# A change to a kernel

A Trainium2 kernel in Tile. Each change is traced through the code before it is run; then its result is given, and at the end why.

## The inputs

From the reference program:

~~~python
D_MODEL = 1024
BATCH = 1
SEQ = 256
DEPTH = 2
HEAD_DIM = 64
BLOCK = 128
WINDOW = 128
A_Q_HEADS = 8
A_KV_HEADS = 2
A_GROUP = A_Q_HEADS // A_KV_HEADS
B_HEADS = 4
B_V_DIM = 2 * HEAD_DIM
D_FF = 2816
RMS_EPS = 1e-6
NEG_INF = -1e30
A_Q_COLS = A_Q_HEADS * HEAD_DIM
A_KV_COLS = A_KV_HEADS * HEAD_DIM
B_QK_COLS = B_HEADS * 2 * HEAD_DIM
B_V_COLS = B_HEADS * B_V_DIM
IN_COLS = A_Q_COLS + 2 * A_KV_COLS + 2 * B_QK_COLS + B_V_COLS
MIX_WIDTH = A_Q_COLS + B_V_COLS
SPLITS = list(np.cumsum([A_Q_COLS, A_KV_COLS, A_KV_COLS, B_QK_COLS, B_QK_COLS]))
kernel_name = "hybrid_swa_sink_diffattn_alibi_macaron"
_drawn_inputs = setup_inputs
def setup_inputs(seed: int = 0) -> dict:
    key = jax.random.key(seed)
    ks = jax.random.split(key, 24)
    f32 = jnp.float32
    def nrm(k, shape, scale):
        return jax.random.normal(k, shape, f32) * scale
    def gain(k, shape):
        return 1.0 + 0.02 * jax.random.normal(k, shape, f32)
    return {
        "x": jax.random.normal(ks[0], (BATCH, SEQ, D_MODEL), f32),
        "ffn1_norm": gain(ks[1], (DEPTH, D_MODEL)),
        "ffn1_w_gate": nrm(ks[2], (DEPTH, D_MODEL, D_FF), D_MODEL ** -0.5),
        "ffn1_w_up": nrm(ks[3], (DEPTH, D_MODEL, D_FF), D_MODEL ** -0.5),
        "ffn1_w_down": nrm(ks[4], (DEPTH, D_FF, D_MODEL), D_FF ** -0.5),
        "mix_norm": gain(ks[5], (DEPTH, D_MODEL)),
        "w_in": nrm(ks[6], (DEPTH, D_MODEL, IN_COLS), D_MODEL ** -0.5),
        "sink": nrm(ks[7], (DEPTH, A_Q_HEADS), 0.5),
        "lam_q1": nrm(ks[8], (DEPTH, HEAD_DIM), 0.1),
        "lam_k1": nrm(ks[9], (DEPTH, HEAD_DIM), 0.1),
        "lam_q2": nrm(ks[10], (DEPTH, HEAD_DIM), 0.1),
        "lam_k2": nrm(ks[11], (DEPTH, HEAD_DIM), 0.1),
        "diff_subln": gain(ks[12], (DEPTH, B_V_DIM)),
        "w_out": nrm(ks[13], (DEPTH, MIX_WIDTH, D_MODEL), MIX_WIDTH ** -0.5),
        "ffn2_norm": gain(ks[14], (DEPTH, D_MODEL)),
        "ffn2_w_gate": nrm(ks[15], (DEPTH, D_MODEL, D_FF), D_MODEL ** -0.5),
        "ffn2_w_up": nrm(ks[16], (DEPTH, D_MODEL, D_FF), D_MODEL ** -0.5),
        "ffn2_w_down": nrm(ks[17], (DEPTH, D_FF, D_MODEL), D_FF ** -0.5),
        "final_norm": gain(ks[18], (D_MODEL,)),
    }
def setup_inputs(seed=0):
    import zlib
    import numpy as np
    out = dict(_drawn_inputs(seed))
    spreads = {}
    factors = {'ffn1_norm': 4.012,
     'sink': 47.0,
     'lam_q1': 2.725,
     'diff_subln': 18.475,
     'ffn2_norm': 5.64,
     'final_norm': 8.422,
     'lam_k2': 4.095}
    for name, (base, spread) in spreads.items():
        noise = np.random.default_rng([zlib.crc32(name.encode()), seed]).standard_normal(out[name].shape)
        drawn = base * np.exp(spread * noise) if base else spread * noise
        out[name] = __import__('jax').numpy.asarray(drawn.astype(out[name].dtype))
    for name, factor in factors.items():
        out[name] = (out[name] * factor).astype(out[name].dtype)
    return out
~~~

## The kernel

This version passes the check below. Lines that stand in the diff are not repeated here, as marked.

~~~python
import math
from contextlib import ExitStack
import concourse.bass as bass
import concourse.tile as tile
from concourse import mybir
from concourse.masks import make_identity
from concourse._compat import with_exitstack
F32 = mybir.dt.float32
F32R = mybir.dt.float32r
AF = mybir.ActivationFunctionType
ALU = mybir.AluOpType
P = 128
D = 1024
S = 256
DEPTH = 2
# ... lines 16 to 21 stand in the diff
BIG = 1e33
LOOK = 2
N_RAW, N_HI, N_LO = 3, 3, 3
N_S4 = 18
@with_exitstack
def trunk(ctx: ExitStack, tc: tile.TileContext, x, n1, g1, u1, d1, nm, w_in, sink,
          lq1, lk1, lq2, lk2, subln, w_out, n2, g2, u2, d2, nf, out):
    nc = tc.nc
    pe, act, dve, pool, sp = nc.tensor, nc.scalar, nc.vector, nc.gpsimd, nc.sync
    const = ctx.enter_context(tc.tile_pool(name="const", bufs=1))
    wp = ctx.enter_context(tc.tile_pool(name="wp", bufs=1))
    s4 = ctx.enter_context(tc.tile_pool(name="s4", bufs=N_S4))
    tp = ctx.enter_context(tc.tile_pool(name="tp", bufs=1))
    ps = ctx.enter_context(tc.tile_pool(name="ps", bufs=1, space=bass.MemoryType.PSUM))
    uid = [0]
    def nm_(s):
        uid[0] += 1
        return f"{s}_{uid[0]}"
    def bank():
        return ps.tile([P, 512], F32, tag="ps", bufs=8, name=nm_("ps"))
    def halves(b):
        return b.rearrange("p (a n) -> p a n", a=2)
    def blk(dt=F32R):
        return s4.tile([P, 2, 512], dt, tag="s4", name=nm_("s4"))
    def tmp(tag="tmp", bufs=5, shape=(P, 2, 256), dt=F32):
        return tp.tile(list(shape), dt, tag=tag, bufs=bufs, name=nm_(tag))
    f = lambda t: t.bitcast(F32)
    specs = []
    loaded = {}
    paired = set()
    pooled = set()
    fine = {2, 3}
    def rows(w, c0, n, k0=0, kn=None):
        kn = (w.shape[0] // P if kn is None else kn)
        return w[k0 * P:(k0 + kn) * P, c0:c0 + n].rearrange("(k p) n -> p k n", p=P)
    def plain(w, c0, n, k0=0, kn=None):
        src = rows(w, c0, n, k0, kn)
        kn = src.shape[1]
        return (kn, n, lambda t: [(t, src)])
    def emit_load(i):
        kn, n, moves = specs[i]
        raw = wp.tile([P, kn, n], F32, tag="raw", bufs=N_RAW, name=nm_("raw"))
        hi = wp.tile([P, kn, n], F32R, tag="whi", bufs=N_HI, name=nm_("whi"))
        lo = wp.tile([P, kn, n], F32R, tag="wlo", bufs=N_LO, name=nm_("wlo"))
        loaded[i] = (hi, lo)
        cuts = [0, kn // 2, kn] if i > 1 and (i not in fine or kn < 4) else [kn * j // 4 for j in range(5)]
        for dst, src in moves(raw):
            if i > 1:
                sp.dma_start(dst, src)
            else:
                for a, b in zip(cuts, cuts[1:]):
                    sp.dma_start(dst[:, a:b], src[:, a:b])
                    yield
        for a, b in zip(cuts, cuts[1:]):
            if n == D:
                views = [(t[0][:, a:b, c:c + 512], t[1][:, a:b, c:c + 512], t[2][:, a:b, c:c + 512])
                         for t in [(raw, hi, lo)] for c in (0, 512)]
            elif i not in paired:
                views = [(raw[:, a:b], hi[:, a:b], lo[:, a:b])]
            else:
                views = [(raw.rearrange("p k (s c d) -> p c k s d", s=2, c=2)[:, c, a:b],
                          hi.rearrange("p k (c s d) -> p c k s d", s=2, c=2)[:, c, a:b],
                          lo.rearrange("p k (c s d) -> p c k s d", s=2, c=2)[:, c, a:b]) for c in range(2)]
            for r_, h_, l_ in views:
                act.copy(h_, r_)
                eng = pool if i in pooled and a in cuts[2:] else dve
                eng.tensor_tensor(l_, r_, f(h_), op=ALU.subtract)
            if i < 2:
                yield
    nxt = [0, 0]
    def weights():
        i = nxt[0]
        nxt[0] += 1
        while i > 1 and nxt[1] <= min(i + LOOK, len(specs) - 1):
            for _ in emit_load(nxt[1]):
                pass
# ... lines 98 to 116 stand in the diff
            specs.append(plain(wi, c0, 256))
        specs.append(plain(wi, KA, 256))
        for c in range(2):
            def qa_moves(t, c=c, wi=wi):
                return [(t[:, :, h * P:(h + 1) * P], rows(wi, QA + h * 256 + c * P, P)) for h in range(2)]
            paired.add(len(specs))
            specs.append((KC, 256, qa_moves))
        for k0 in (0, 4):
            specs.append(plain(wi, VB, 512, k0, 4))
        pooled.update(range(mixed + 4, len(specs)))
        wo = w_out[l]
        for k0 in (4, 6):
            specs.append(plain(wo, 0, D, k0, 2))
        for k0 in (0, 2):
            def o_moves(t, k0=k0, wo=wo):
                return [(t[g * 64:g * 64 + 64], wo[g * 256 + k0 * 64:g * 256 + (k0 + 2) * 64].rearrange("(k p) n -> p k n", p=64))
# ... lines 133 to 190 stand in the diff
    ones = const.tile([P, P], F32, name="ones")
    pool.memset(ones, 1.0)
    mhalf = const.tile([P, 8], F32, name="mhalf")
    pool.memset(mhalf, -0.5)
    gcol = const.tile([P, NG], F32, name="gcol")
    gsl = bank()
    pe.transpose(gsl[:, 0:16], grow1, ident[:16, :16])
# ... lines 198 to 214 stand in the diff
    distA = const.tile([P, 2, S], F32, name="distA")
    qscA = const.tile([P, 4], F32, name="qscA")
    qscB = const.tile([P, 4], F32, name="qscB")
    snk = const.tile([P, DEPTH, 4, 2, 2], F32, name="snk")
    snk_in = const.tile([P, DEPTH * 8], F32, name="snk_in")
    nsnk = const.tile([P, DEPTH, 4, 2, 2], F32, name="nsnk")
    lin = const.tile([P, 4, DEPTH * 64], F32, name="lin")
    lsum = const.tile([P, 2, DEPTH], F32, name="lsum")
    lpr = const.tile([P, 2, DEPTH * 64], F32, name="lpr")
    nlam = const.tile([P, DEPTH], F32, name="nlam")
    gsub = const.tile([P, DEPTH], F32, name="gsub")
    slopeA = [2.0 ** -(h + 1) for h in range(8)]
    slopeB = [2.0 ** -(2 * (h + 1)) for h in range(4)]
    lam_init = [0.8 - 0.6 * math.exp(-0.3 * l) for l in range(DEPTH)]
    def attention_constants():
        for i, g in enumerate((nm, n2)):
            pool.dma_start(grow[i * 16:(i + 1) * 16], g.rearrange("l (k p) -> (l k) p", p=P))
        pool.dma_start(grow[32:34], subln)
        gsl = bank()
        pe.transpose(gsl[:, 0:NG - 16], grow, ident[:NG - 16, :NG - 16])
        dve.tensor_copy(gcol[:, 16:NG], gsl[:, 0:NG - 16])
        pool.iota(dist_i, pattern=[[P, 2], [-1, S]], base=0, channel_multiplier=1)
        dflat = distB.rearrange("p a b -> p (a b)")
        aflat = distA.rearrange("p a b -> p (a b)")
        dve.tensor_copy(aflat, dist_i)
        dve.scalar_tensor_tensor(dflat, in0=aflat, scalar=-1.0, in1=aflat, op0=ALU.mult, op1=ALU.max)
        dve.tensor_scalar(aflat, dflat, 128.5, BIG, op0=ALU.is_gt, op1=ALU.mult)
        dve.tensor_tensor(aflat, aflat, dflat, op=ALU.add)
        for c in range(4):
            pool.memset(qscA[0:64, c:c + 1], -0.125 / slopeA[c])
            pool.memset(qscA[64:128, c:c + 1], -0.125 / slopeA[c + 4])
            pool.memset(qscB[:, c:c + 1], -0.125 / slopeB[c])
        pool.dma_start(snk_in, sink.rearrange("l h -> (l h)").partition_broadcast(P))
        sv = snk_in.rearrange("p (l s c) -> p l c s", l=DEPTH, s=2)
        for t in range(2):
            for l in range(DEPTH):
                pool.tensor_copy(snk[:, l, :, t, :], sv[:, l])
        pool.tensor_scalar(nsnk.rearrange("p a b c d -> p (a b c d)"), snk.rearrange("p a b c d -> p (a b c d)"),
                           -1.0, 0.0, op0=ALU.mult, op1=ALU.add)
        for i, a in enumerate((lq1, lk1, lq2, lk2)):
            pool.dma_start(lin[:, i], a.rearrange("l d -> (l d)").partition_broadcast(P))
    def make_lam():
        for i in range(2):
            pool.tensor_tensor(lpr[:, i], lin[:, 2 * i], lin[:, 2 * i + 1], op=ALU.mult)
        dve.tensor_reduce(lsum.rearrange("p a b -> p (a b)"),
                          lpr.rearrange("p a (l d) -> p (a l) d", l=DEPTH), axis=mybir.AxisListType.X, op=ALU.add)
        lex = const.tile([P, 2, DEPTH], F32, name="lex")
        act.activation(lex, lsum, AF.Exp)
        dve.tensor_tensor(nlam, lex[:, 1], lex[:, 0], op=ALU.subtract)
# ... lines 264 to 284 stand in the diff
    def bc(r, n=2):
        return r.unsqueeze(1).to_broadcast([P, n, S])
    KALL = [(k, k) for k in range(KC)]
    def narrow(acc, w, j, xs, kcs, first, last):
        hi, lo = w
        for i, (wk, xk) in enumerate(kcs):
            wh = hi[:, wk, j * P:(j + 1) * P]
            wl = lo[:, wk, j * P:(j + 1) * P]
            xv = xs[xk // 2][:, xk % 2]
# ... lines 294 to 367 stand in the diff
        den_a = tmp("den_a", 1, (P, 4, 4))
        def k_finish(t, n, names):
            kt = blk()
            split(kt[:, :n], t[:, :n])
            for i in range(n):
                kbs[names[i]] = kt[:, i]
        def rmul(sl):
            t = tmp()
            dve.tensor_tensor(t, sl, bc(norm.R), op=ALU.mult)
            return t
        def q_finish(sl, sc):
            t = tmp()
            q = tp.tile([P, 2, 512], F32R, tag="q", bufs=3, name=nm_("q"))
            for i in range(2):
                dve.scalar_tensor_tensor(t[:, i], in0=sl[:, i], scalar=sc[i], in1=norm.R, op0=ALU.mult, op1=ALU.mult)
            split(q, t)
            return [q[:, 0], q[:, 1]]
        def scores(q, kb, dist, slopes, init, den):
            sl = [bank(), bank()]
            for t in range(2):
                qh, ql = slice(t * P, (t + 1) * P), slice(S + t * P, S + (t + 1) * P)
                kh, kl = slice(0, S), slice(S, 512)
                for i, (qc, kc) in enumerate(((qh, kh), (ql, kh), (qh, kl))):
                    for a in range(2):
                        pp = slice(a * 64, a * 64 + 64)
                        pe.matmul(sl[a][:, t * S:(t + 1) * S], lhsT=q[pp, qc], rhs=kb[pp, kc],
                                  start=i == 0 and t == 0, stop=i == 2 and t == 1)
            e = blk(F32)
            negm = tmp("negm", 4, (P, 4))
            for t in range(2):
                for a in range(2):
                    n = 2 * t + a
                    c = slice(a * 256, a * 256 + 256)
                    dve.tensor_tensor_reduce(out=e[:, t, c], in0=sl[a][:, t * S:(t + 1) * S], in1=dist[:, t], scale=slopes[a],
                                             scalar=init[n], op0=ALU.add, op1=ALU.min, accum_out=negm[:, n:n + 1])
                    act.activation(e[:, t, c], e[:, t, c], AF.Exp, scale=-1.0, bias=negm[:, n:n + 1],
                                   accum_out=den[:, n:n + 1])
            return e, negm
        def soft_b(h, q):
            den = den_b[:, h]
            e, _ = scores(q, kbs["b", h], distB, [slopeB[h]] * 2, [3e38] * 4, den)
            d2 = den.rearrange("p (t a) -> p a t", a=2)
            r = tmp("rc", 4, (P, 2))
            dve.reciprocal(r, d2[:, 1])
            dve.scalar_tensor_tensor(r, in0=r, scalar=nlam[:, l:l + 1], in1=d2[:, 0], op0=ALU.mult, op1=ALU.mult)
            for t in range(2):
                dve.scalar_tensor_tensor(e[:, t, 0:256], in0=e[:, t, 256:512], scalar=r[:, t:t + 1],
                                         in1=e[:, t, 0:256], op0=ALU.mult, op1=ALU.add)
            return e
        def soft_a(c, q):
            ns = nsnk[:, l, c].rearrange("p t s -> p (t s)")
            den = den_a[:, c]
            e, negm = scores(q, kbs["a"], distA, [slopeA[c], slopeA[c + 4]], [ns[:, n:n + 1] for n in range(4)], den)
            es = tmp("es", 4, (P, 4))
            dve.tensor_tensor(es, negm, snk[:, l, c].rearrange("p t s -> p (t s)"), op=ALU.add)
# ... lines 423 to 429 stand in the diff
        q1 = q_finish(ngroup(norm, weights()), [qscB[:, 2:3], qscB[:, 3:4]])
        a_b = [soft_b(0, q0[0]), soft_b(1, q0[1])]
        tkv = rmul(ngroup(norm, weights()))
        k_finish(tkv, 1, ["a"])
        a_b += [soft_b(2, q1[0]), soft_b(3, q1[1])]
        qA0 = q_finish(ngroup(norm, weights()), [qscA[:, 0:1], qscA[:, 1:2]])
        vsl = halves(bank())
        vA = tmp("vA", 1, (P, 2, P))
        for kc in range(2):
            pe.transpose(vsl[:, kc, 0:P], tkv[:, 1, kc * P:(kc + 1) * P], ident)
        act.copy(vA, vsl[:, :, 0:P])
        qA1 = q_finish(ngroup(norm, weights()), [qscA[:, 2:3], qscA[:, 3:4]])
        p_a = [soft_a(0, qA0[0]), soft_a(1, qA0[1])]
        def keys_first(pick):
            out_ = blk(F32)
            for kc in range(2):
                tsl = bank()
                for i in range(4):
                    pe.transpose(tsl[:, i * P:(i + 1) * P], pick(kc, i), ident)
                (act.copy if kc == 0 else dve.tensor_copy)(out_[:, kc], tsl)
            return out_
        def keys_first_b(hp):
            return keys_first(lambda kc, i: a_b[2 * hp + i // 2][:, i % 2, kc * P:(kc + 1) * P])
        def keys_first_a(c):
            return keys_first(lambda kc, i: p_a[c][:, i % 2, (i // 2) * 256 + kc * P:(i // 2) * 256 + (kc + 1) * P])
        aT = [keys_first_b(0)]
        vB = tp.tile([P, 2, 512], F32, tag="v", bufs=1, name=nm_("v"))
        vsl = [bank() for _ in range(2)]
        for k0 in (0, 4):
            hi, lo = weights()
            for k in range(4):
                kk = k0 + k
                xv = norm.xs[kk // 2][:, kk % 2]
                for t in range(2):
                    xh, xl = xv[:, t * P:(t + 1) * P], xv[:, S + t * P:S + (t + 1) * P]
                    pe.matmul(vsl[t], lhsT=xh, rhs=hi[:, k], start=kk == 0, stop=False)
                    pe.matmul(vsl[t], lhsT=xl, rhs=hi[:, k], start=False, stop=False)
                    pe.matmul(vsl[t], lhsT=xh, rhs=lo[:, k], start=False, stop=kk == KC - 1)
            if k0 == 0:
                p_a += [soft_a(2, qA1[0]), soft_a(3, qA1[1])]
                aT.append(keys_first_b(1))
                pT = [keys_first_a(0)]
        for t in range(2):
            act.activation(vB[:, t], vsl[t], AF.Copy, scale=norm.r[:, t:t + 1])
        for c in range(1, 4):
            pT.append(keys_first_a(c))
        oT = [blk() for _ in range(4)]
        osl = [bank() for _ in range(2)]
        for t in range(2):
            for h in range(HB):
                for kc in range(2):
                    c0 = (h % 2) * 256 + t * P
                    pe.matmul(osl[t][:, h * P:(h + 1) * P], lhsT=aT[h // 2][:, kc, c0:c0 + P],
                              rhs=vB[:, kc, h * P:(h + 1) * P], start=kc == 0, stop=kc == 1)
        oa = [bank() for _ in range(2)]
        for t in range(2):
            for c in range(4):
                for a in range(2):
                    for kc in range(2):
                        c0 = a * 256 + t * P
                        pe.matmul(oa[t][:, c * P + a * 64:c * P + a * 64 + 64], lhsT=pT[c][:, kc, c0:c0 + P],
                                  rhs=vA[:, kc, a * 64:a * 64 + 64], start=kc == 0, stop=kc == 1)
        ss = tmp("ss", 1, (P, 2, HB))
        for h in range(HB):
            for t in range(2):
                j_ = tmp("junk", 2, (P, P))
                act.activation(j_, osl[t][:, h * P:(h + 1) * P], AF.Square, accum_out=ss[:, t, h:h + 1])
        d1 = den_b.rearrange("p h (t a) -> p a t h", a=2)[:, 0]
        dd = tmp("dd", 1, (P, 2, HB))
        dve.scalar_tensor_tensor(dd, in0=d1, scalar=EPS, in1=d1, op0=ALU.mult, op1=ALU.mult)
        dve.scalar_tensor_tensor(ss, in0=ss, scalar=1.0 / P, in1=dd, op0=ALU.mult, op1=ALU.add)
        rb = tmp("rb", 1, (P, 2, HB))
        pool.tensor_tensor(rb.rearrange("p t h -> p (t h)"), ss.rearrange("p t h -> p (t h)"), mhalf, op=ALU.pow)
        on = blk(F32)
        for t in range(2):
            dve.tensor_tensor(on[:, t].rearrange("p (h d) -> p h d", h=HB), osl[t].rearrange("p (h d) -> p h d", h=HB),
                              rb[:, t].unsqueeze(2).to_broadcast([P, HB, P]), op=ALU.mult)
        ra = tmp("ra", 1, (P, 4, 4))
        dve.reciprocal(ra, den_a)
        oan = blk(F32)
        for t in range(2):
            dve.tensor_tensor(oan[:, t].rearrange("p (c a d) -> p c a d", c=4, a=2),
                              oa[t].rearrange("p (c a d) -> p c a d", c=4, a=2),
                              ra[:, :, 2 * t:2 * t + 2].unsqueeze(3).to_broadcast([P, 4, 2, 64]), op=ALU.mult)
        def turned(o):
            tsl = [bank(), bank()]
            for c in range(4):
                for t in range(2):
                    pe.transpose(tsl[c // 2][:, (c % 2) * 256 + t * P:(c % 2) * 256 + (t + 1) * P],
                                 o[:, t, c * P:(c + 1) * P], ident)
            return [halves(b) for b in tsl]
        for hp, src in enumerate(turned(on)):
            dst = oT[2 + hp]
# ... lines 523 to 620 stand in the diff
_OUTS = [((1, S, D), "float32")]
def kernel(**inputs):
    import numpy as _np
    import concourse.bacc as _bacc
    import concourse.tile as _tile
    from concourse import mybir as _mybir
    from concourse.bass_utils import run_bass_kernel_spmd as _run
    nc = _bacc.Bacc("TRN2", target_bir_lowering=False, num_devices=1)
    arrays, args = {}, []
    for name in _INS:
        a = _np.ascontiguousarray(inputs[name])
        arrays[f"in_{name}_dram"] = a
        args.append(nc.dram_tensor(f"in_{name}_dram", a.shape, _mybir.dt.from_np(a.dtype), kind="ExternalInput").ap())
    for i, (shape, dtype) in enumerate(_OUTS):
        dt = _mybir.dt.from_np(_np.dtype(dtype))
        args.append(nc.dram_tensor(f"out_{i}_dram", shape, dt, kind="ExternalOutput").ap())
    with _tile.TileContext(nc, schedule_with_timeline_sim=True) as tc:
        trunk(tc, *args)
    r = _run(nc, [arrays], core_ids=[0])
    got = tuple(r.results[0][f"out_{i}_dram"] for i in range(len(_OUTS)))
    return got[0]
~~~

## The check

Each version is built for the chip and then run in the instruction-level simulator with its race detector on. The run must end, and the outputs must be finite and agree with the reference within bounds. A version can fail by a data race, a semaphore race, a deadlock, NaN or inf, wrong values, a read of memory that it has not written, or a refusal by the build. The simulator fills memory that was never written with NaN and refuses most reads of bytes that still belong to an earlier tile. Tile gives a tile its slot at its first write; tiles of one tag take their slots in the order in which the code first writes them, while other ready work may be reordered; a deadlock over slots is found when the kernel is built.

## Change 1, to the kernel above

~~~diff
--- before.py
+++ after.py
@@ -16,6 +16,7 @@
 FF = 2816
 KC = D // P
 FC = FF // P
+NGRP = FF // 512
 HB = 4
 EPS = 1e-6
 QA, KA, VA, QB, KB, VB = 0, 512, 640, 768, 1280, 1792
@@ -98,19 +99,21 @@
             nxt[1] += 1
         return loaded.pop(i)
     for l in range(DEPTH):
-        def ffn_specs(wg, wu, wd, last):
-            for b in range(FC // 2):
-                specs.append(plain(wg[l], b * 256, 256))
-                specs.append(plain(wu[l], b * 256, 256))
-            if not last:
-                for j in range(4):
-                    for k0 in (0, 8, 16):
-                        specs.append(plain(wd[l], j * 256, 256, k0, min(8, FC - k0)))
-            else:
-                for j in range(2):
-                    for k0 in range(0, FC, 4):
-                        specs.append(plain(wd[l], j * 512, 512, k0, min(4, FC - k0)))
-        ffn_specs(g1, u1, d1, False)
+        def ffn_specs(wg, wu, wd):
+            down = lambda g, h: plain(wd[l], h * 512, 512, 4 * g, 4)
+            for k0 in (0, 4):
+                specs.extend(plain(w[l], 0, 512, k0, 4) for w in (wg, wu))
+            for g in range(1, NGRP):
+                specs.extend(plain(w[l], g * 512, 512, k0, 4) for w in (wg, wu) for k0 in (0, 4))
+                specs.extend(down(g - 1, h) for h in range(2))
+            for k0 in (0, 4):
+                def gu_moves(t, k0=k0, ws=(wg[l], wu[l])):
+                    return [(t[:, :, h * 256:h * 256 + 256], rows(w, FF - 256, 256, k0, 4)) for h, w in enumerate(ws)]
+                specs.append((4, 512, gu_moves))
+            specs.append(down(NGRP - 1, 0))
+            specs.append(plain(wd[l], 0, D, 4 * NGRP, 2))
+            specs.append(down(NGRP - 1, 1))
+        ffn_specs(g1, u1, d1)
         wi = w_in[l]
         mixed = len(specs)
         for c0 in (KB, KB + 256, QB, QB + 256):
@@ -133,58 +136,51 @@
                         for g in range(2)]
             specs.append((2, D, o_moves))
         fine.update(range(mixed + 2, len(specs)))
-        ffn_specs(g2, u2, d2, l == DEPTH - 1)
-    xt = const.tile([P, KC, S], F32, name="xt")
+        ffn_specs(g2, u2, d2)
+    xk = const.tile([P, 2, D], F32, name="xk")
     class Norm:
         def __init__(self, g0):
             self.g0, self.xs = g0, []
-            self.acc = tmp("acc", 2, (P, S))
-        def pair(self, j, spare_act=False):
+            self.ss = tmp("nss", 2, (P, 2, 4))
+        def squares(self, t, c, n):
+            j_ = tmp("junk", 2, (P, 512))
+            self.last = act.activation(j_[:, :n], xk[:, t, c:c + n], AF.Square, accum_out=self.ss[:, t, c // 256:c // 256 + 1])
+        def pair(self, j):
+            sl = halves(bank())
+            for i in range(2):
+                for t in range(2):
+                    pe.transpose(sl[:, i, t * P:(t + 1) * P], xk[:, t, (2 * j + i) * P:(2 * j + i + 1) * P], ident)
             xs = blk()
             for i in range(2):
                 g = gcol[:, self.g0 + 2 * j + i:self.g0 + 2 * j + i + 1]
-                act.activation(xs[:, i, 0:S], xt[:, 2 * j + i], AF.Identity, scale=g)
-                dve.scalar_tensor_tensor(xs[:, i, S:512], in0=xt[:, 2 * j + i], scalar=g, in1=f(xs[:, i, 0:S]),
+                act.activation(xs[:, i, 0:S], sl[:, i], AF.Identity, scale=g)
+                dve.scalar_tensor_tensor(xs[:, i, S:512], in0=sl[:, i], scalar=g, in1=f(xs[:, i, 0:S]),
                                          op0=ALU.mult, op1=ALU.subtract)
             self.xs.append(xs)
-            sq = tmp("sq", 2)
-            if spare_act:
-                pool.tensor_tensor(sq, xt[:, 2 * j:2 * j + 2], xt[:, 2 * j:2 * j + 2], op=ALU.mult)
-            else:
-                act.activation(sq, xt[:, 2 * j:2 * j + 2], AF.Square)
-            eng = dve if j == 3 else pool
-            if j == 0:
-                eng.tensor_tensor(self.acc, sq[:, 0], sq[:, 1], op=ALU.add)
-            else:
-                eng.tensor_tensor(sq[:, 0], sq[:, 0], sq[:, 1], op=ALU.add)
-                self.last = (self.last if j == 3 else None, eng.tensor_tensor(self.acc, self.acc, sq[:, 0], op=ALU.add))[j < 3]
-        def stats(self, sl):
-            for t in range(2):
-                pe.matmul(sl[:, t:t + 1], lhsT=self.acc[:, t * P:(t + 1) * P], rhs=ones[:, 0:1], start=True, stop=True)
+        def stats(self, n=512):
             ms = tmp("ms", 2, (P, 2))
-            dve.tensor_scalar(ms, sl[:, 0:2], 1.0 / D, EPS, op0=ALU.mult, op1=ALU.add)
+            dve.tensor_reduce(ms, self.ss.rearrange("p t (h q) -> p t h q", q=n // 256)[:, :, :, 0],
+                              axis=mybir.AxisListType.X, op=ALU.add)
+            dve.tensor_scalar(ms, ms, 1.0 / D, EPS, op0=ALU.mult, op1=ALU.add)
             self.r = tmp("r", 2, (P, 2))
             pool.tensor_tensor(self.r, ms, mhalf[:, 0:2], op=ALU.pow)
+            self.hr = tmp("hr", 2, (P, 2))
+            dve.tensor_scalar_mul(self.hr, self.r, 0.5)
+        def spread(self, sl):
             dg = tmp("dg", 1, (P, S))
             for t in range(2):
                 dve.tensor_scalar_mul(dg[:, t * P:(t + 1) * P], ident, self.r[:, t:t + 1])
-            pe.matmul(sl[:, S:512], lhsT=ones, rhs=dg, start=True, stop=True)
-            self.R = tmp("R", 2, (P, S))
-            act.copy(self.R, sl[:, S:512])
-            self.hR = tmp("hR", 2, (P, S))
-            act.mul(self.hR, sl[:, S:512], 0.5)
-            self.hr = tmp("hr", 2, (P, 2))
-            dve.tensor_scalar_mul(self.hr, self.r, 0.5)
+            pe.matmul(sl[:, 0:S], lhsT=ones, rhs=dg, start=True, stop=True)
+            self.R = tmp("R", 1, (P, S))
+            act.copy(self.R, sl[:, 0:S])
     NG = 6 * KC + 2
     grow1 = const.tile([16, P], F32, name="grow1")
     ident = const.tile([P, P], F32, name="ident")
     make_identity(nc, ident)
     pool.dma_start(grow1, n1.rearrange("l (k p) -> (l k) p", p=P))
-    xin = [blk(F32) for _ in range(2)]
-    xin = [xin[j // 2][:, j % 2].rearrange("p (t d) -> p t d", t=2) for j in range(4)]
     early = [emit_load(0), emit_load(1)]
     for j in range(4):
-        sp.dma_start(xin[j], x[0].rearrange("(t p) d -> p t d", p=P)[:, :, j * 256:(j + 1) * 256])
+        sp.dma_start(xk[:, :, j * 256:(j + 1) * 256], x[0].rearrange("(t p) d -> p t d", p=P)[:, :, j * 256:(j + 1) * 256])
         for e in early:
             next(e)
     nxt[1] = 2
@@ -198,17 +194,15 @@
     dve.tensor_copy(gcol[:, 0:16], gsl[:, 0:16])
     norm = Norm(0)
     def take_x(k):
-        for j in ((0, 1), (2, 3), (), ())[k]:
-            take_pair(j)
-    def take_pair(j):
-        sl = halves(bank())
-        for i in range(2):
+        if k < 2:
+            for j in (2 * k, 2 * k + 1):
+                norm.pair(j)
+                for e in early:
+                    next(e)
+        else:
             for t in range(2):
-                pe.transpose(sl[:, i, t * P:(t + 1) * P], xin[j][:, t, i * P:(i + 1) * P], ident)
-        (dve.tensor_copy if j % 2 else act.copy)(xt[:, 2 * j:2 * j + 2], sl)
-        norm.pair(j, j < 3)
-        for e in early:
-            next(e)
+                for h in range(2):
+                    norm.squares(t, h * 512, 512)
     grow = const.tile([NG - 16, P], F32, name="grow")
     dist_i = const.tile([P, 512], mybir.dt.int32, name="dist_i")
     distB = const.tile([P, 2, S], F32, name="distB")
@@ -264,21 +258,15 @@
         for l in range(DEPTH):
             dve.tensor_scalar_add(nlam[:, l:l + 1], nlam[:, l:l + 1], -lam_init[l])
             dve.tensor_scalar_mul(gsub[:, l:l + 1], gcol[:, 48 + l:49 + l], 1.0 - lam_init[l])
-    def wide(acc, w, j, xs, kcs, first, last):
+    def tokens(accs, xs, w, k0, ks=range(4), first=0, last=KC - 1, tc=None):
         hi, lo = w
-        for i, (wk, xk) in enumerate(kcs):
-            wh = hi[:, wk, j * P:(j + 1) * P]
-            wl = lo[:, wk, j * P:(j + 1) * P]
-            xv = xs[xk // 2][:, xk % 2]
-            pe.matmul(acc, lhsT=wh, rhs=xv, start=first and i == 0, stop=False)
-            pe.matmul(acc[:, 0:S], lhsT=wl, rhs=xv[:, 0:S], start=False, stop=last and i == len(kcs) - 1)
-    def both(sl, n=2):
-        c = tmp()
-        t = tmp()
-        for i in range(n):
-            act.copy(c[:, i], sl[i][:, S:512])
-            dve.tensor_tensor(t[:, i], sl[i][:, 0:S], c[:, i], op=ALU.add)
-        return t
+        for k, t in (tc or [(k, t) for k in ks for t in range(2)]):
+            kk = k0 + k
+            xv = xs[kk // 2][:, kk % 2]
+            xh, xl = xv[:, t * P:(t + 1) * P], xv[:, S + t * P:S + (t + 1) * P]
+            pe.matmul(accs[t], lhsT=xh, rhs=hi[:, k], start=kk == first, stop=False)
+            pe.matmul(accs[t], lhsT=xl, rhs=hi[:, k], start=False, stop=False)
+            pe.matmul(accs[t], lhsT=xh, rhs=lo[:, k], start=False, stop=kk == (last if isinstance(last, int) else last[t]))
     def split(dst, src, scale=None):
         act.copy(dst[:, :, 0:S], src)
         dve.tensor_tensor(dst[:, :, S:512], src, f(dst[:, :, 0:S]), op=ALU.subtract)
@@ -294,74 +282,110 @@
             pe.matmul(acc, lhsT=wh, rhs=xv[:, 0:S], start=first and i == 0 and j == 0, stop=False)
             pe.matmul(acc, lhsT=wh, rhs=xv[:, S:512], start=False, stop=False)
             pe.matmul(acc, lhsT=wl, rhs=xv[:, 0:S], start=False, stop=last and i == len(kcs) - 1 and j == 1)
-    def first_groups(norm, ws, mm=None, before=None):
-        if mm is None:
-            mm, sls = wide, [[bank(), bank()] for _ in ws]
-        else:
-            sls = [halves(bank()) for _ in ws]
+    def first_groups(norm, ws):
+        sls = [halves(bank()) for _ in ws]
         for k in range(0, KC, 2):
-            if before is not None:
-                before(k // 2)
+            if k == 4:
+                norm.late()
             for w, sl in zip(ws, sls):
                 for j in range(2):
-                    mm(sl[j] if mm is wide else sl[:, j], w, j, norm.xs, KALL[k:k + 2], k == 0, k == KC - 2)
-        norm.stats(bank())
+                    narrow(sl[:, j], w, j, norm.xs, KALL[k:k + 2], k == 0, k == KC - 2)
+        norm.spread(bank())
         return sls
-    def group(norm, w):
-        sl = [bank(), bank()]
-        for j in range(2):
-            wide(sl[j], w, j, norm.xs, KALL, True, True)
-        return sl
     def ngroup(norm, w):
         sl = halves(bank())
         for j in range(2):
             narrow(sl[:, j], w, j, norm.xs, KALL, True, True)
         return sl
-    def ffn_up(norm, aside=None, before=None):
-        hT = []
-        def finish(gs, us):
-            g = both(gs)
-            dve.tensor_tensor(g, g, bc(norm.R), op=ALU.mult)
-            act.activation(g, g, AF.Silu)
-            u = both(us)
-            dve.tensor_tensor(u, u, g, op=ALU.mult)
-            h = blk()
-            split(h, u)
-            hT.append(h)
-        for b in range(FC // 2):
-            if b == 0:
-                wg = weights()
-                wu = weights()
-                gs, us = first_groups(norm, (wg, wu), before=before)
-            else:
-                gs = group(norm, weights())
-                us = group(norm, weights())
-            finish(gs, us)
-            if b == 3 and aside is not None:
+    class Residual:
+        def __init__(self, nxt, accs):
+            self.nxt, self.accs = nxt, accs
+        def add(self, h, t):
+            xv = xk[:, t, h * 512:(h + 1) * 512]
+            dve.tensor_tensor(xv, xv, self.accs[h][t], op=ALU.add)
+            self.nxt.squares(t, h * 512, 512)
+        def turn(self, h):
+            for j in (2 * h, 2 * h + 1):
+                self.nxt.pair(j)
+    def ffn(norm, aside=None, before=None, final=False):
+        def gate(acc, t):
+            g = tmp().rearrange("p a n -> p (a n)")
+            n = acc.shape[1]
+            act.activation(g[:, :n], acc, AF.Silu, scale=norm.r[:, t:t + 1])
+            return g[:, :n]
+        def up(h, acc, g, t):
+            n = acc.shape[1]
+            dve.scalar_tensor_tensor(h[:, t, :n], in0=acc, scalar=norm.hr[:, t:t + 1], in1=g, op0=ALU.mult, op1=ALU.mult)
+        def hidden(gs, us):
+            h = blk(F32)
+            for t in range(2):
+                up(h, us[t], gate(gs[t], t), t)
+            return h
+        def turn(hs, n):
+            out_ = []
+            for i in range(n):
+                sl = halves(bank())
+                for c in range(2):
+                    for t in range(2):
+                        pe.transpose(sl[:, c, t * P:(t + 1) * P], hs[:, t, (2 * i + c) * P:(2 * i + c + 1) * P], ident)
+                hb = blk()
+                split(hb, sl)
+                out_.append(hb)
+            return out_
+        accs = [[bank(), bank()] for _ in range(2)]
+        def down(hT, g, h, w):
+            tokens(accs[h], [None] * (2 * g) + hT, w, 4 * g, last=(FC - 1, 4 * (NGRP - 1) - 1) if final and h else FC - 1)
+        gs, us = [bank(), bank()], [bank(), bank()]
+        for k0 in (0, 4):
+            if before is not None:
+                before(k0 // 4)
+            elif k0 == 4:
+                norm.late()
+            for sl in (gs, us):
+                tokens(sl, norm.xs, weights(), k0)
+        if before is not None:
+            before(2)
+            norm.stats()
+        h = hidden(gs, us)
+        for g in range(1, NGRP):
+            hT = turn(h, 2)
+            gs, us = [bank(), bank()], [bank(), bank()]
+            for sl in (gs, us):
+                for k0 in (0, 4):
+                    tokens(sl, norm.xs, weights(), k0)
+            h = hidden(gs, us)
+            for hh in range(2):
+                down(hT, g - 1, hh, weights())
+            if g == 2 and aside is not None:
                 with tc.issue_after(norm.last.ins):
                     aside()
-        return hT
-    def ffn_down(norm, hT, nxt_norm):
-        for j in range(4):
-            sl = [bank(), bank()] if j < 3 else halves(bank())
-            for k0 in (0, 8, 16):
-                w = weights()
-                n = min(8, FC - k0)
-                for i in range(2):
-                    ks = [(k, k0 + k) for k in range(n)]
-                    if j < 3:
-                        wide(sl[i], w, i, hT, ks, k0 == 0, k0 == 16)
-                    else:
-                        narrow(sl[:, i], w, i, hT, ks, k0 == 0, k0 == 16)
-            if j < 3:
-                t = both(sl)
-                dve.tensor_tensor(t, t, bc(norm.hR), op=ALU.mult)
-            else:
-                t = tmp()
-                dve.tensor_tensor(t, sl, bc(norm.hR), op=ALU.mult)
-            xj = xt[:, 2 * j:2 * j + 2]
-            dve.tensor_tensor(xj, xj, t, op=ALU.add)
-            nxt_norm.pair(j)
+        hT = turn(h, 2)
+        gu = [bank(), bank()]
+        for k0 in (0, 4):
+            tokens(gu, norm.xs, weights(), k0)
+        h = hidden([b[:, 0:256] for b in gu], [b[:, 256:512] for b in gu])
+        down(hT, NGRP - 1, 0, weights())
+        hE = [None] * (2 * NGRP) + turn(h, 1)
+        wE = [t.rearrange("p k (h n) -> p h k n", h=2) for t in weights()]
+        def end(h, tc=None, acc=None, c=0):
+            tokens(accs[h] if acc is None else [acc, acc], hE, [t[:, h, :, c:c + 512 if acc is None else c + 256] for t in wE],
+                   4 * NGRP, range(2), 0, FC - 1, tc)
+        return accs, hT, end, weights
+    def ffn_close(parts, nxt):
+        accs, hT, end, w = parts
+        res = Residual(nxt, accs)
+        end(0, [(k, t) for t in range(2) for k in range(2)])
+        for t in range(2):
+            res.add(0, t)
+        tokens(accs[1], [None] * (2 * (NGRP - 1)) + hT, w(), 4 * (NGRP - 1), first=0, last=FC - 1)
+        res.turn(0)
+        end(1, [(k, t) for t in range(2) for k in range(2)])
+        for t in range(2):
+            res.add(1, t)
+        def late():
+            res.turn(1)
+            nxt.stats()
+        nxt.late = late
     def mix(l, norm, nxt_norm):
         kbs = {}
         den_b = tmp("den_b", 1, (P, HB, 4))
@@ -423,7 +447,7 @@
             act.activation(es, es, AF.Exp)
             dve.tensor_tensor(den, den, es, op=ALU.add)
             return e
-        s0, s1 = first_groups(norm, (weights(), weights()), narrow)
+        s0, s1 = first_groups(norm, (weights(), weights()))
         k_finish(rmul(s0), 2, [("b", 0), ("b", 1)])
         k_finish(rmul(s1), 2, [("b", 2), ("b", 3)])
         q0 = q_finish(ngroup(norm, weights()), [qscB[:, 0:1], qscB[:, 1:2]])
@@ -523,98 +547,87 @@
             act.activation(dst[:, :, 0:S], src, AF.Copy, scale=gsub[:, l:l + 1])
             dve.scalar_tensor_tensor(dst[:, :, S:512], in0=src, scalar=gsub[:, l:l + 1], in1=f(dst[:, :, 0:S]),
                                      op0=ALU.mult, op1=ALU.subtract)
-        pj = [halves(bank()) for _ in range(4)]
-        def out_part(k0, first, last):
-            hi, lo = [t.rearrange("p k (j n) -> p k j n", j=4) for t in weights()]
-            for j in range(4):
-                for i in range(2):
-                    narrow(pj[j][:, i], (hi[:, :, j], lo[:, :, j]), i, oT, [(k, k0 + k) for k in range(2)], first, last)
-                if last:
-                    xj = xt[:, 2 * j:2 * j + 2]
-                    dve.tensor_tensor(xj, xj, pj[j], op=ALU.add)
-                    nxt_norm.pair(j)
-        out_part(4, True, False)
+        accs = [[bank(), bank()] for _ in range(2)]
+        res = Residual(nxt_norm, accs)
+        def out_part(w, k0, h, tc=None):
+            tokens(accs[h], oT, [t.rearrange("p k (h n) -> p h k n", h=2)[:, h] for t in w], k0, range(2), 4, 3, tc)
+        w = weights()
+        for h in range(2):
+            out_part(w, 4, h)
         for cp, src in enumerate(turned(oan)):
             split(oT[cp], src)
-        out_part(6, False, False)
-        out_part(0, False, False)
-        out_part(2, False, True)
-    xk = []
-    def tokens_first():
-        for t in range(2):
-            xk.append(blk(F32))
-            sl = [bank(), bank()]
-            for c in range(KC):
-                pe.transpose(sl[c // 4][:, (c % 4) * P:(c % 4 + 1) * P], xt[:, c, t * P:(t + 1) * P], ident)
-            act.copy(xk[t][:, 0], sl[0])
-            dve.tensor_copy(xk[t][:, 1], sl[1])
-        gf = blk(F32)
-        sp.dma_start(gf.rearrange("p a n -> p (a n)"), nf.partition_broadcast(P))
-        xk.append(gf)
+        w = weights()
+        for h in range(2):
+            out_part(w, 6, h)
+        ws = [weights(), weights()]
+        by_tokens = [(k, t) for t in range(2) for k in range(2)]
+        out_part(ws[0], 0, 0)
+        out_part(ws[1], 2, 0, by_tokens)
+        for t in range(2):
+            res.add(0, t)
+        out_part(ws[0], 0, 1)
+        res.turn(0)
+        out_part(ws[1], 2, 1, by_tokens)
+        for t in range(2):
+            res.add(1, t)
+        def late():
+            res.turn(1)
+            nxt_norm.stats()
+        nxt_norm.late = late
+    fss = const.tile([P, 2, 4], F32, name="fss")
+    gf = []
+    def final_gain():
+        gf.append(blk(F32))
+        sp.dma_start(gf[0].rearrange("p a n -> p (a n)"), nf.partition_broadcast(P))
+        pool.memset(fss, 0.0)
     for l in range(DEPTH):
-        hT = ffn_up(norm, attention_constants, take_x) if l == 0 else ffn_up(norm)
+        final = l == DEPTH - 1
+        parts = ffn(norm, attention_constants, take_x) if l == 0 else ffn(norm)
         norm_m = Norm(16 + l * 8)
-        ffn_down(norm, hT, norm_m)
+        ffn_close(parts, norm_m)
         if l == 0:
             make_lam()
         norm2 = Norm(32 + l * 8)
         mix(l, norm_m, norm2)
-        hT = ffn_up(norm2, tokens_first if l == DEPTH - 1 else None)
-        if l < DEPTH - 1:
+        parts = ffn(norm2, final_gain if final else None, final=final)
+        if not final:
             norm = Norm((l + 1) * 8)
-            ffn_down(norm2, hT, norm)
-    ss = tmp("fss", 1, (P, 2, 4))
-    def close(t, j, c0, n, acc):
-        xv = xk[t][:, j, c0:c0 + n]
-        dve.scalar_tensor_tensor(xv, in0=acc, scalar=norm2.hr[:, t:t + 1], in1=xv, op0=ALU.mult, op1=ALU.add)
+            ffn_close(parts, norm)
+    def close(t, c0, n, acc):
+        xv = xk[:, t, c0:c0 + n]
+        dve.tensor_tensor(xv, acc, xv, op=ALU.add)
         jk = tmp().rearrange("p a n -> p (a n)")
-        i = 2 * j + c0 // 256
-        act.activation(jk[:, :n], xv, AF.Square, accum_out=ss[:, t, i:i + 1])
-        if n == 512:
-            pool.memset(ss[:, t, i + 1:i + 2], 0.0)
-        if j == 0:
-            pool.tensor_tensor(xv, xv, xk[2][:, 0], op=ALU.mult)
+        act.activation(jk[:, :n], xv, AF.Square, accum_out=fss[:, t, c0 // 256:c0 // 256 + 1])
+        if c0 == 0:
+            pool.tensor_tensor(xv, xv, gf[0][:, 0], op=ALU.mult)
     def finish(t):
         rf = tmp("rf", 2, (P, 1))
-        dve.tensor_reduce(rf, ss[:, t], axis=mybir.AxisListType.X, op=ALU.add)
+        dve.tensor_reduce(rf, fss[:, t], axis=mybir.AxisListType.X, op=ALU.add)
         dve.tensor_scalar(rf, rf, 1.0 / D, EPS, op0=ALU.mult, op1=ALU.add)
         pool.tensor_tensor(rf, rf, mhalf[:, 0:1], op=ALU.pow)
         ob = blk(F32)
-        act.mul(ob[:, 0], xk[t][:, 0], rf)
-        dve.scalar_tensor_tensor(ob[:, 1], in0=xk[t][:, 1], scalar=rf, in1=xk[2][:, 1], op0=ALU.mult, op1=ALU.mult)
+        act.mul(ob[:, 0], xk[:, t, 0:512], rf)
+        dve.scalar_tensor_tensor(ob[:, 1], in0=xk[:, t, 512:D], scalar=rf, in1=gf[0][:, 1], op0=ALU.mult, op1=ALU.mult)
         for j in range(2):
             sp.dma_start(out[0, t * P:(t + 1) * P, j * 512:(j + 1) * 512], ob[:, j])
-    for j in range(2):
-        flat = bank()
-        if j == 0:
-            accs = [[(0, 512, flat)], [(0, 512, bank())]]
-        else:
-            accs = [[(0, 512, flat)], [(0, 256, bank()[:, 0:256]), (256, 512, bank()[:, 0:256])]]
-        k0 = 0
-        for tiles in ([1, 1, 1, 3] if j == 1 else [1] * 6):
-            ws = [weights() for _ in range(tiles)]
-            n = min(4 * tiles, FC - k0)
-            ks = range(k0, k0 + n)
-            if k0 + n < FC:
-                order = [(kk, t, h) for kk in ks for t in range(2) for h in range(len(accs[t]))]
-            elif j == 0:
-                order = [(kk, t, h) for t in range(2) for h in range(len(accs[t])) for kk in ks]
-            else:
-                order = [(kk, 0, 0) for kk in ks] + [(kk, 1, h) for kk in ks[:-4] for h in range(2)]
-                order += [(kk, 1, h) for h in range(2) for kk in ks[-4:]]
-            for kk, t, h in order:
-                a, b, acc = accs[t][h]
-                hi, lo = [w[:, (kk - k0) % 4] for w in ws[(kk - k0) // 4]]
-                hv = hT[kk // 2][:, kk % 2]
-                hh, hl = hv[:, t * P:(t + 1) * P], hv[:, S + t * P:S + (t + 1) * P]
-                pe.matmul(acc, lhsT=hh, rhs=hi[:, a:b], start=kk == 0, stop=False)
-                pe.matmul(acc, lhsT=hl, rhs=hi[:, a:b], start=False, stop=False)
-                pe.matmul(acc, lhsT=hh, rhs=lo[:, a:b], start=False, stop=kk == FC - 1)
-                if kk == FC - 1:
-                    close(t, j, a, b - a, acc)
-                    if j == 1 and b == 512:
-                        finish(t)
-            k0 += n
+    accs, hT, end, w = parts
+    end(0, [(k, t) for t in range(2) for k in range(2)])
+    for t in range(2):
+        close(t, 0, 512, accs[0][t])
+    dve.tensor_tensor(xk[:, 1, 512:D], xk[:, 1, 512:D], accs[1][1], op=ALU.add)
+    hT = [None] * (2 * (NGRP - 1)) + hT
+    w = w()
+    tokens(accs[1], hT, w, 4 * (NGRP - 1), last=FC - 1, tc=[(k, 0) for k in range(4)])
+    end(1, [(k, 0) for k in range(2)])
+    close(0, 512, 512, accs[1][0])
+    finish(0)
+    for c in (0, 256):
+        acc = bank()[:, 0:256]
+        cols = [t[:, :, c:c + 256] for t in w]
+        tokens([None, acc], hT, cols, 4 * (NGRP - 1), first=4 * (NGRP - 1), last=FC - 1, tc=[(k, 1) for k in range(4)])
+        end(1, [(k, 1) for k in range(2)], acc, c)
+        close(1, 512 + c, 256, acc)
+    finish(1)
 _INS = ["x", "ffn1_norm", "ffn1_w_gate", "ffn1_w_up", "ffn1_w_down", "mix_norm", "w_in", "sink",
         "lam_q1", "lam_k1", "lam_q2", "lam_k2", "diff_subln", "w_out",
         "ffn2_norm", "ffn2_w_gate", "ffn2_w_up", "ffn2_w_down", "final_norm"]
~~~

### Trace

**Step 1. Hunks in order.**
- `NGRP = FF // 512` = 5, with FC = 22 and KC = 8.
- `ffn_specs`: the load order and shapes change. Specs 0 and 1 become [P, 4, 512] (tags raw, whi, wlo).
- `xt` gives way to `xk` [P, 2, D]. `Norm` gains `squares`, a `pair` that transposes from `xk` into a bank, `stats` and `spread`. `xin` goes, and x is loaded straight into `xk`.
- `take_x` runs pairs and `early` steps for k = 0 and 1, and squares for k = 2.
- `wide` and `both` go. `tokens` comes, with accumulators `accs[t]`, one per bank.
- `first_groups`, `Residual`, `ffn` and `ffn_close` use up to 8 banks and call `late`.
- The output projection uses four banks in `accs`.
- The tail: `fss`, `gf`, `close`, `finish` and split accumulators for t = 1.

**Step 2. Do the specs and `weights()` calls agree in order?** The specs give wg k0=0, wu k0=0, wg k0=4, wu k0=4. The code loops k0 outside and `(gs, us)` inside, which agrees. For g = 1 to 4 both sides give gate 0, gate 4, up 0, up 4, then down(g-1, 0) and down(g-1, 1). At the end: two `gu_moves`, down(4, 0), the [P, 2, D] spec, down(4, 1). The code calls `weights()` twice for `gu`, once in `down(hT, NGRP - 1, 0, weights())`, once for `wE`, and later `w()`. The orders agree.

**Step 3. PSUM banks in `ffn`.** The first trip holds gs and us (4), and the pair banks are drained by `act.activation` and the subtraction. `accs` (4) is first written by `down` for g = 1, after `hidden` has read gs and us. On a middle trip `accs` holds 4, `turn` takes 2 that `split` drains, then gs and us take 4. The demand peaks at 8, and each drain depends only on earlier work. In `ffn_close`, `res.turn(0)` takes banks after `hE` is done. No cycle shows.

**Step 4. Accumulation flags.** Each `accs[h][t]` is its own bank, so a `start` there clears no other group's bits, the hazard the Trainium skill's PSUM page describes. FFN: start at kk = 0, stop at 21. In the last layer `accs[1][1]` stops at 15, is added into `xk`, and kk 16 to 21 restart in fresh banks with `first=4 * (NGRP - 1)` = 16. Projection: kk runs 4, 5, 6, 7, 0 to 3, with first=4 and last=3. In `gu`, gate and up share one accumulator 512 wide, so one start covers both.

**Step 5. Statistics columns.** `squares(t, h * 512, 512)` writes ss columns 0 and 2. `stats()` with n=512 uses q = 2 and takes index 0, hence columns 0 and 2. Both are written. `fss` is zeroed in `final_gain`, then columns 0, 2 and (for t = 1) 3 are filled. `hr` = 0.5·r enters in `up`, so the half residual is kept. These places are sound.

**Step 6. Are the first two weight tiles converted before `tokens` reads them?** `early = [emit_load(0), emit_load(1)]` are generators, advanced only by `next(e)`. For i = 0 the spec is `plain(w[l], 0, 512, k0, 4)`, so kn = 4. In `emit_load`, i > 1 is false, so `cuts` is `[kn * j // 4 for j in range(5)]` = [0, 1, 2, 3, 4]. The DMA loop yields four times, once per k. The conversion loop (`act.copy(h_, r_)` and the subtract) writes one k per cut and yields after each because of `if i < 2: yield`.

The x-loading loop runs j = 0 to 3 with one `next(e)` each, so it consumes the four DMA yields and leaves each generator standing after its fourth DMA. The printed lines from there to `take_x` (ones, mhalf, gcol, the gain transpose) contain no `next`.

In `ffn`, k0 = 0: `before(0)` is `take_x(0)`.
- j = 0: `norm.pair(0)`, then one `next` per generator. Cut (0, 1) is converted: hi[:, 0] and lo[:, 0].
- j = 1: `norm.pair(1)`, then cut (1, 2): hi[:, 1] and lo[:, 1].

Now `tokens(sl, norm.xs, weights(), k0)` runs for gs. `weights()` has i = 0; its `while i > 1` emits nothing, and `loaded.pop(0)` returns the tile pair. `tokens` uses `ks=range(4)`:
- k = 0: hi[:, 0] is written.
- k = 1: hi[:, 1] is written.
- k = 2: `rhs=hi[:, k]` reads hi[:, 2], and later `rhs=lo[:, k]` reads lo[:, 2]. No instruction issued so far writes them.
- k = 3: the same for hi[:, 3] and lo[:, 3].

Then us reads tile 1 in the same way. The writers of k = 2 and 3 come only in `before(1)`, with pairs 2 and 3, after those matmuls in the code.

**Step 7. Can the later writes be ordered ahead?** Tile derives dependencies from the order in which accesses are traced. A copy into hi[:, 2] traced after the matmul that reads it is a write after a read, so it waits for that matmul. Reordering cannot put it first. Nor does an earlier tile supply the bytes: specs 0 and 1 are the first users of whi and wlo, so those columns have never been written. In the old code kn was 8, each cut covered two k, and `before(0)` converted k 0 to 3 while only k 0 and 1 were read. The new [4, 512] shape halves the cut, yet the first `tokens` call needs the whole tile.

**Step 8. Remaining places, briefly.** `weights()` for `wE` and the following `w()` keep two tiles live of three. The prefetch that needs `wE`'s slot waits for `end(1)`, which needs no later tile. The projection's `ws` pair likewise. `norm.last` is an activation result from `squares`, set before `aside` uses `.ins`. VectorE operations read at most one PSUM tensor each: `up` takes acc from PSUM and g from SBUF, and `pair` takes `sl` from PSUM and xs from SBUF. No second fault is met here.

**Step 9. Weighing.** The read in step 6 is certain on every schedule, and it sits in the kernel's first projection. hi[:, 2:4] and lo[:, 2:4] of the first gate and up tiles are read before anything writes them. The simulator holds NaN there, so the symptom could also be reported as NaN in gs and us. The fault itself is a read of memory never written, and that is the forecast.

Verdict before the run: it reads memory that it has not written, or goes out of bounds (chance of passing: 4 in 100).

### Result

The version read memory that it had not written, or went out of bounds.

~~~text
RuntimeError: Attempt to read data for sbuf tensor whi_2_80 (id: 10) accessed memory that's uninitialized
~~~

## Trying a fix

Step 6 found this fault. The message's `whi_2_80` is a high-part tile under the `whi` tag, likely that of spec 0, whose columns 2 and 3 are still unwritten. The repair must convert all four cuts of both early tiles before `tokens` first runs.

~~~diff
--- before.py
+++ after.py
@@ -198,5 +198,5 @@
             for j in (2 * k, 2 * k + 1):
                 norm.pair(j)
-                for e in early:
+                for e in (early * 2 if k == 0 else ()):
                     next(e)
         else:
~~~

Each of pairs 0 and 1 now advances both generators twice, so all four cuts are written before the first matmul. Pairs 2 and 3 advance nothing: each generator takes eight steps in all, as many as it yields, so no exhausted one is called. Tile and bank counts stay the same. The remaining risk is a second fault in the long rewrite that this one hid, though bank demand, flags and load order recount cleanly. Chance of passing: 87 in 100.

The patched version passed the check.

The run confirms that with all four cuts of both early tiles converted in `take_x(0)`, the check passes, on the simulator, not on a chip. The patch cures the fault and keeps the change's shapes. It gives up tracing cuts 2 and 3 behind pairs 2 and 3. "must convert all four cuts of both early tiles before `tokens` first runs" is too strong: the first call reads tile 0 alone, so tile 1 may follow.

## Why change 1 failed

The deciding rule is the check's own: a matmul whose `rhs` reads memory that the version has not written is refused. A later write in the trace cannot serve an earlier read. Before the change, kn = 8 made each cut two k wide, so the same two `next(e)` steps stayed ahead of the reader.

A chip would be harmed too (not run): the matmul would take leftover SBUF bytes as weights, since the code traces the conversion after the read.

The trace in hindsight. Step 6 decided the case and holds, as does step 7 on the order of the later writes. Step 1 is loose where it lets `Residual` and `ffn_close` call `late`: only `first_groups` and `ffn` call it, and `ffn_close` and `mix` define it. The result settles step 9's doubt between NaN and an unwritten read: the read itself was refused. The patched version passed with the lines of steps 3 (banks), 4 (flags), 5 (statistics) and 8 (weight slots) unchanged, so the check finds no second fault there. No step rested on left-out lines.

To carry over. When a tile filled piecewise by a generator changes shape, recount the steps taken before the first reader and the pieces that this reader touches in one call, against the new cut size.
